# A change to a kernel

A Trainium2 kernel in raw Bass. Each change is traced through the code before it is run; then its result is given, and at the end why.

## The inputs

From the reference program:

~~~python
D_MODEL = 1024
BATCH = 1
SEQ = 512
DEPTH = 1
CHUNK = 64
Q_BLOCK = 128
PLE_DIM = 256
D_MIX = D_MODEL
D_ATTN = D_MIX // 2
D_CONV = D_MIX - D_ATTN
N_HEADS_A = 4
HEAD_DIM_V = D_ATTN // N_HEADS_A
HEAD_DIM_QK = HEAD_DIM_V // 2
CONV_WIDTH = 3
N_IN_PARTS = 8
D_IN = 4 * D_ATTN + 4 * D_CONV
EPS = 1e-6
SUBLN_EPS = 1e-5
DEPTH_2 = 2
N_MIXERS = 2
FOURIER_GROUPS = 4
FOURIER_GROUP_DIM = D_MODEL // FOURIER_GROUPS
RET_HEADS = 4
RET_QK_DIM = D_MODEL // RET_HEADS
RET_V_DIM = 2 * RET_QK_DIM
RET_CHUNK = 128
ROPE_BASE = 10000.0
D_FF = -(-8 * D_MODEL // (3 * 256)) * 256
_drawn_inputs = setup_inputs
def setup_inputs(seed=0):
    out = dict(first_inputs(seed))
    for name, value in second_inputs(seed + 1).items():
        if name != "x":
            out[name + "_2"] = value
    return out
def setup_inputs(seed=0):
    import zlib
    import numpy as np
    out = dict(_drawn_inputs(seed))
    spreads = {}
    factors = {'lambda_k1': 4.164,
     'lambda_q2': 4.39,
     'subln_gain': 6.354,
     'post_norm_gain': 4.275,
     'ple_norm_gain': 7.597,
     'b_ada_2': 5.312,
     'norm_mix_g_2': 44.333,
     'norm_ffn_g_2': 8.0,
     'final_norm_g_2': 8.049,
     'b_ada_final_2': 4.289}
    for name, (base, spread) in spreads.items():
        noise = np.random.default_rng([zlib.crc32(name.encode()), seed]).standard_normal(out[name].shape)
        drawn = base * np.exp(spread * noise) if base else spread * noise
        out[name] = __import__('jax').numpy.asarray(drawn.astype(out[name].dtype))
    for name, factor in factors.items():
        out[name] = (out[name] * factor).astype(out[name].dtype)
    return out
~~~

## The kernel

This version passes the check below. Parts that the changes do not touch are left out, as marked.

~~~python
import concourse.bass as bass
from concourse import mybir
from contextlib import ExitStack
P = 128
S = 512
D = 1024
KD = D // P
NH = 4
FF = 2816
FT = FF // P
NF = S // 2 + 2
HALF = (12, FT - 12)
# ... lines 13 to 28 left out
for _name, _n in (("pre", KD), ("post", KD), ("ple", KD), ("final", KD), ("subln", 1), ("conv", 3 * NH),
                  ("c", KD), ("b_ada", N_ADA * KD), ("mix", 2 * KD), ("ffn", 2 * KD), ("lam", 4 * 64),
                  ("slope", NH), ("ident", P)):
# ... lines 32 to 43 left out
CH = {}
_c = 0
for _name, _n in (("body", 8 * NH), ("out", 8), ("ple", 2), ("gate", 8), ("dft1", 1), ("dft2", 2), ("fout", 8),
# ... lines 47 to 49 left out
    CH[_name] = _c
    _c += _n
N_LOAD = _c
N_CHUNK = N_LOAD + 2
TI = {}
_c = 0
for _name, _n in (("body", 8 * NH), ("out", 8), ("ple", 8), ("gate", 8), ("dft1", 8), ("dft2", 8), ("fout", 8),
# ... lines 57 to 59 left out
    TI[_name] = _c
    _c += _n
# ... lines 62 to 67 left out
for _name, _order in (("fout", (4, 3, 0, 1, 2, 5, 6, 4)), ("down0a", (4, 5, 0, 1, 2, 3, 4, 5)), ("down0b", (4, 5, 0, 1, 2, 3, 4, 5)),
                      ("down1a", (4, 5, 0, 1, 2, 3, 4, 5)), ("down1b", (4, 5, 0, 1, 2, 3, 4, 5))):
    for _m, _b in enumerate(_order):
        BANK[TI[_name] + _m] = _b
BANK[TI["dft1"] + 7], BANK[TI["dft2"]] = BANK[TI["dft1"] + 1], BANK[TI["dft1"]]
for _t in range(TI["ret"], TI["up1a"]):
    BANK[_t] = (_t - TI["ret"]) % 7
for _b in BANK:
    TURN.append(_turns[_b])
# ... lines 77 to 83 stand in the diff
    _c += _n
class At:
    def __init__(self, i=None, **per):
        self.i, self.per = i, per
    def __call__(self, kind, n):
        return n if self.i is None else self.i * self.per[kind] + n
    def pieces(self, c):
        return QUARTERS * c if self.i is None else self.i * (QUARTERS * self.per["chunk"]) + QUARTERS * c
class Head(At):
    def __call__(self, kind, n):
        ahead = self.per[kind] if kind in ("aux", "four", "three", "one", "sixteen") else 0
# ... lines 95 to 97 left out
def build(nc, W, ADA, XT, PT, COLS, DIST, ROPE, DECAY, OUT):
# ... lines 99 to 101 left out
    with ctx:
        def sb(name, shape, dt=fp32):
            return ctx.enter_context(nc.sbuf_tensor(name, shape, dt))
        def sem(name):
            return ctx.enter_context(nc.semaphore(name))
# ... lines 107 to 110 left out
        ada_acc = sb("ada_acc", [P, 1024])
        X = sb("X", [P, KD, S])
        a_hi = sb("a_hi", [P, KD, S], f32r)
        a_lo = sb("a_lo", [P, KD, S], f32r)
# ... lines 115 to 122 left out
        ones = ones_r[:, :].bitcast(fp32)
        small = sb("small", [P, 72])
        mod_rows = sb("mod_rows", [P, (N_ADA + 1) * KD])
        mod = mod_rows[:, KD:]
        gs = sb("gs", [P, 5 * KD])
# ... lines 128 to 132 left out
        aux = banks[:, 7, :]
# ... lines 134 to 146 left out
        ada_col = small[:, 64:72]
# ... lines 148 to 158 left out
        MIX, E = area(0, 8), area(8, 8)
        PV = scr[:, 16 * S:18 * S]
        XH, XL = b_hi, b_lo
# ... lines 162 to 177 left out
        EDGE_W = area(4, 2).rearrange("p k s -> p (k s)")
# ... lines 179 to 192 left out
        raw_in = [sem(f"raw_in{s}") for s in range(RING)]
        whi = sem("whi")
        wlo = sem("wlo")
        w_used = sem("w_used")
        ada_in = [sem(f"ada_in{s}") for s in range(ADA_RING)]
        ada_sum, ada_folded = sem("ada_sum"), sem("ada_folded")
        ada_moved, ada_made = sem("ada_moved"), sem("ada_made")
        x_in = [sem(f"x_in{m}") for m in range(KD)]
        first_in, first_hi, rest_in, start_hi = sem("first_in"), sem("first_hi"), sem("rest_in"), sem("start_hi")
        cols_in, p_in, dist_in, rope_in, dec_in = (
            sem(n) for n in ("cols_in", "p_in", "dist_in", "rope_in", "dec_in"))
        const = sem("const")
        link_s = sem("dve_link")
        tile_ready, raw_ready, z_ready = sem("tile_ready"), sem("raw_ready"), sem("z_ready")
        pre_sum = sem("pre_sum")
        bank_read = [sem(f"bank_read{b}") for b in range(7)]
        aux_ready, aux_free = sem("aux_ready"), sem("aux_free")
        sq_ready, sq_added, r_ready = sem("sq_ready"), sem("sq_added"), sem("r_ready")
        res_done = sem("res_done")
        h_ready, h_hi, a_ready = sem("h_ready"), sem("h_hi"), sem("a_ready")
        lam_in, lam_e = sem("lam_in"), sem("lam_e")
        qk_scaled, qk_high = sem("qk_scaled"), sem("qk_high")
        za_t, sc_ready, sc_read, nm_ready, ex_ready, w_ready = (
            sem(n) for n in ("za_t", "sc_ready", "sc_read", "nm_ready", "ex_ready", "w_ready"))
        o_sum_hi, o_sum_lo = sem("o_sum_hi"), sem("o_sum_lo")
        v_hi, wt_hi, pv_ready, o_copied, o_sq, o_r, o_out, mix_hi, mix_ready = (
            sem(n) for n in ("v_hi", "wt_hi", "pv_ready", "o_copied", "o_sq", "o_r", "o_out", "mix_hi",
                             "mix_ready"))
        zc_t, cv_out = sem("zc_t"), sem("cv_out")
        y_sum, y_rest, sum_hi, sum_lo = (sem(n) for n in ("y_sum", "y_rest", "sum_hi", "sum_lo"))
        p_hi, p_ready = sem("p_hi"), sem("p_ready")
        x_new, xg_hi, xg_ready, e_ready = (sem(n) for n in ("x_new", "xg_hi", "xg_ready", "e_ready"))
        gt_s, xh, xl, shift_hi, shift_ready = (
# ... lines 226 to 233 stand in the diff
            sem(n) for n in ("half_h", "half_hi", "half_a", "half_scaled", "half_done", "fin"))
        hid_t, hid_hi, hid_ready = (sem(n) for n in ("hid_t", "hid_hi", "hid_ready"))
        signs, mid_ready, z_mirrored, z_sum, sine_done = (
            sem(n) for n in ("signs", "mid_ready", "z_mirrored", "z_sum", "sine_done"))
        x_scaled, x_done = sem("x_scaled"), sem("x_done")
        rot, rot_hi, rot_ready, v_mean, vv_hi, v_ready, gg_t, pd, pd_hi, y_sq, y_qs, y_r, y_f, y_hi, y_ready = (
            sem(n) for n in ("rot", "rot_hi", "rot_ready", "v_mean", "vv_hi", "v_ready", "gg_t", "pd", "pd_hi",
                             "y_sq", "y_qs", "y_r", "y_f", "y_hi", "y_ready"))
        out_done, e_ln, post_ln = sem("out_done"), sem("e_ln"), sem("post_ln")
# ... lines 243 to 252 left out
        NORMS = dict(pre=0, post=1, ple=2, four=3, ffn0=4, rnorm=5, ffn1=6, final=7)
        def col(name, n=0, k=1):
            return cols[:, COL[name] + n:COL[name] + n + k]
# ... lines 256 to 258 left out
        front_tile = {4: TI["fout"] + 1, 6: TI["retout"], 7: TI["down1b"] + 2}
# ... lines 260 to 264 left out
        def embedding_square(m):
            return banks[:, BANK[TI["ple"] + 6 + m % 2], :] if m else sqsum[:, :]
# ... lines 267 to 272 left out
        def read_out(ins, t):
            ins.then_inc(bank_read[BANK[t]], 1)
        def wait_read(eng, at, t):
            eng.wait_ge(bank_read[BANK[t]], at("bank", TURN[t] + 1))
        flat = At()
        @block.sync
        def _(sp):
# ... lines 280 to 285 left out
            def load_ada(at, a, first=False):
                if not first:
                    sp.wait_ge(ada_sum, at("ada", a - ADA_RING + 1))
# ... lines 289 to 332 left out
            sp.wait_ge(edge_zero, 1)
            r0, step = CH["fout"] + 2, P // NH
            for g in range(NH - 1):
                sp.dma_start(EDGE_W[step * g:step * g + 1, 0:S], W[r0 + g][0:1, S:2 * S]).then_inc(edge_in, 16)
            pairs = W[r0 + NH - 1][0:1, :].rearrange("o (m two j) -> o m two j", two=2, j=P)
            sp.dma_start(EDGE_W[step * (NH - 1):step * (NH - 1) + 1, 0:S].rearrange("o (m j) -> o m j", j=P),
                         pairs[:, :, 1, :]).then_inc(edge_in, 16)
            for m in range(NH, KD):
                pairs = W[r0 + m][0:1, :].rearrange("o (g two j) -> o g two j", two=2, j=P)
                for g in range(NH):
                    sp.dma_start(EDGE_W[step * g:step * g + 1, m * P:(m + 1) * P],
                                 pairs[:, g, 1, :]).then_inc(edge_in, 16)
# ... lines 345 to 359 left out
        def _(pool):
            def lo_part(at, c, first=False):
                pool.wait_ge(whi, at("chunk", c + 1))
                for q in range(QUARTERS):
                    part = slice(q * QW, (q + 1) * QW)
                    pool.tensor_tensor(w_lo[:, c % RING, part], w_raw[:, c % RING, part],
                                       w_hi[:, c % RING, part].bitcast(fp32), ALU.subtract).then_inc(wlo, 1)
            for c in range(2):
                for q in range(QUARTERS):
# ... lines 369 to 371 left out
                    pool.tensor_tensor(w_lo[:, c, part], w_raw[:, c, part], w_hi[:, c, part].bitcast(fp32),
                                       ALU.subtract).then_inc(wlo, 1)
            for c in range(2, 4):
                lo_part(flat, c)
            def lo_parts(first, last):
                n = (last - first) // 4
                with pool.Fori(0, n) as i:
                    at = At(i, chunk=4)
                    for s in range(4):
                        lo_part(at, first + s)
                for c in range(first + 4 * n, last):
                    lo_part(flat, c)
            lo_parts(4, CH["fout"])
            pool.wait_ge(xl, KD)
            pool.memset(EDGE_W, 0.0).then_inc(edge_zero, 1)
            for n in range(2):
                c = CH["fout"] + n
                even, odd = fout_blocks(n, 0), fout_blocks(n, 1)
                pool.wait_ge(raw_in[c % RING], 16 * (c // RING + 1))
                pool.memset(odd[0:1, :], 0.0).then_inc(even_sum, 1)
                pool.wait_ge(even_sum, 3 * n + 1)
                pool.tensor_tensor(even, even, odd, ALU.add).then_inc(even_sum, 1)
                pool.wait_ge(even_sum, 3 * n + 2)
# ... lines 395 to 401 stand in the diff
            def split_w(at, c, first=False, free=False):
                if c >= N_LOAD:
                    return
                if at.i is None and 0 <= c - CH["fout"] < KD:
                    act.wait_ge(w_sum, c - CH["fout"] + 1)
                else:
                    act.wait_ge(raw_in[c % RING], at("slot", 16 * (c // RING + 1)))
                if not first and not free:
                    act.wait_ge(w_used, at("chunk", c - RING + 1))
                act.activation(w_hi[:, c % RING, :], w_raw[:, c % RING, :], ACT.Copy).then_inc(whi, 1)
# ... lines 412 to 416 left out
            def rsqrt(u, n, eps, done, at=flat):
                act.preload_act_table_set("natural_log_exp_and_others")
                act.wait_ge(aux_ready, at("aux", u + 1))
                act.activation(rinv[:, :], aux, ACT.Ln, bias=eps, scale=1.0 / n).then_inc(aux_free, 1)
                act.wait_ge(aux_free, at("aux", u + 1))
                act.activation(rinv[:, :], rinv[:, :], ACT.Exp, scale=-0.5).then_inc(done, 1)
            def vector(g):
                return lambda m: mod[:, KD * g + m:KD * g + m + 1]
# ... lines 425 to 431 stand in the diff
                ins.then_inc(ada_moved, 1)
            def split_squares(v):
                for n, m in enumerate(SPLIT[v]):
                    act.wait_ge(half_read, SPLIT_AT[v] + n + 1)
                    if v == 4:
                        wait_read(act, flat, front_tile[v] + n)
                    act.activation(front_of(v, m), X[:, m, FRONT], ACT.Square).then_inc(half_sq, 1)
# ... lines 439 to 442 left out
            def front_rsqrt(v):
                act.wait_ge(half_stats, v - 3)
                act.activation(rinv[:, FRONT], aux[:, FRONT], ACT.Ln, bias=eps6, scale=1.0 / D).then_inc(half_ln, 1)
                act.wait_ge(half_ln, v - 3)
                act.activation(rinv[:, FRONT], rinv[:, FRONT], ACT.Exp, scale=-0.5).then_inc(half_r, 1)
            def back_rsqrt(u):
                act.wait_ge(aux_ready, u + 1)
                act.activation(rinv[:, BACK], aux[:, BACK], ACT.Ln, bias=eps6, scale=1.0 / D).then_inc(aux_free, 1)
                act.wait_ge(aux_free, u + 1)
                act.activation(rinv[:, BACK], rinv[:, BACK], ACT.Exp, scale=-0.5).then_inc(r_ready, 1)
            def split_norm(v, a, u, t0, shift, c):
                def hi(m, part):
                    act.activation(a_hi[:, m, part], normed_of(m, part), ACT.Identity,
# ... lines 456 to 488 left out
            def halves(c):
                if c:
                    act.activation(w_hi[:, c, 0:HT * 2], w_raw[:, c, 0:HT * 2], ACT.Copy).then_inc(first_hi, 1)
                act.wait_ge(raw_in[c], 16)
                act.activation(w_hi[:, c, HT * 2:], w_raw[:, c, HT * 2:], ACT.Copy).then_inc(whi, 1)
            for m in range(KD):
                act.wait_ge(x_in[m], 16)
                act.activation(a_hi[:, m, :], X[:, m, :], ACT.Identity, bias=zero,
                               scale=col("pre", m)).then_inc(h_hi, 1)
# ... lines 498 to 514 left out
            act.wait_ge(aux_ready, AUX["pre"] + 1)
            act.activation(RPRE, aux, ACT.Ln, bias=eps6, scale=1.0 / D).then_inc(aux_free, 1)
            act.wait_ge(aux_free, AUX["pre"] + 1)
            act.activation(RPRE, RPRE, ACT.Exp, scale=-0.5).then_inc(r_ready, 1)
            act.activation(ctanh, col("c", 0, KD), ACT.Tanh, scale=0.5).then_inc(lam_e, 1)
# ... lines 520 to 526 left out
            def weights_hi(at, b):
                n = (b + 1) * P
                act.wait_ge(aux_ready, at("aux", AUX["body"] + 1 + b + 1))
                src = aux[:, 0:min(n, 3 * P)].rearrange("p (s q) -> p s q", q=P)
                ins = act.activation(query_block(b_hi, b), src, ACT.Copy)
                if b == 3:
                    ins = act.activation(key_rows(b_hi)[:, key_row(3)], aux[:, 3 * P:S], ACT.Copy)
                ins.then_inc(wt_hi, 1)
            with act.Fori(0, NH) as i:
                at = At(i, chunk=8, slot=32, tile=8, bank=2, aux=6, unit=4, one=1, two=2, eight=8, vector=1)
                split_w(at, c0 + 4)
                for n in range(2):
                    act.wait_ge(qk_scaled, at("two", n + 1))
                    act.activation(qk_hi[n], banks[:, BANK[t0 + n], :], ACT.Copy).then_inc(qk_high, 1)
# ... lines 541 to 543 left out
                act.activation(tmp[:, 1, :], banks[:, 3, :], ACT.Tanh, scale=0.5).then_inc(za_t, 1)
                exps(at, 0)
                act.wait_ge(aux_ready, at("aux", AUX["body"] + 1))
                act.activation(b_hi[:, 8, :], aux, ACT.Copy).then_inc(v_hi, 1)
# ... lines 548 to 560 left out
                act.activation(tmp[:, 1, :], banks[:, 3, :], ACT.Tanh, scale=0.5).then_inc(zc_t, 1)
# ... lines 562 to 567 left out
                act.activation(b_hi[:, bass.ds(i + 4, 1), :].rearrange("p a s -> p (a s)"), tmp[:, 0, :], ACT.Copy,
                               scale=0.5).then_inc(mix_hi, 1)
# ... lines 570 to 572 left out
                act.activation(b_hi[:, bass.ds(i, 1), :].rearrange("p a s -> p (a s)"), tmp[:, 0, :],
                               ACT.Copy).then_inc(mix_hi, 1)
            act.dma_start(PV, PT).then_inc(p_in, 16)
            c0, t0 = CH["out"], TI["out"]
            for n in range(8):
# ... lines 578 to 581 left out
                if n == 2:
                    act.wait_ge(p_in, 16)
                    act.activation(b_hi[:, 8:10, :].rearrange("p k s -> p (k s)"), PV, ACT.Copy).then_inc(p_hi, 1)
# ... lines 585 to 594 left out
            def x_high(m):
                act.wait_ge(x_new, m + 1)
                act.activation(a_hi[:, m, :], X[:, m, :], ACT.Copy).then_inc(xg_hi, 1)
# ... lines 598 to 600 left out
            act.wait_ge(aux_ready, AUX["post"] + 1)
            act.activation(rinv[:, :], aux, ACT.Ln, bias=eps6, scale=1.0 / D).then_inc(post_ln, 1)
            act.wait_ge(post_ln, 1)
            act.activation(aux, rinv[:, :], ACT.Exp, scale=-0.5).then_inc(r_ready, 1)
# ... lines 605 to 619 left out
            def sum_high():
                act.wait_ge(sq_added, added(2) + 7)
                act.activation(b_hi[:, 10, :], sqsum[:, :], ACT.Copy).then_inc(sum_hi, 1)
# ... lines 623 to 630 left out
            def gate_tile(m):
                wait_tile(act, flat, t0 + m)
                bank = banks[:, BANK[t0 + m], :]
                act.activation(bank, bank, ACT.Tanh, scale=0.5).then_inc(gt_s, 1)
            def gate_post(m):
# ... lines 636 to 638 left out
                for dst, src in ((XH[:, m, 0:MID], X[:, m, 0:MID]), (XH[:, m, MID:S], X[:, m, S - 1:MID - 1:-1])):
                    ins = act.activation(dst, src, ACT.Identity, bias=zero, scale=gs[:, KD + m:KD + m + 1])
                if m:
                    ins.then_inc(xh, 1)
                else:
                    read_out(ins, t0)
            for n in range(8):
                if n not in (0, 1, 3, 7):
                    split_w(flat, c0 + n + 4)
                if n == 0:
# ... lines 649 to 651 left out
                    act.activation(alternating[:, NF - 2:NF], ones[0:1, 0:2], ACT.Copy).then_inc(signs, 1)
                if n == 1:
                    act.activation(shift_hl[:, :, 0], mod[:, 0:KD], ACT.Copy, scale=float(S)).then_inc(shift_hi, 1)
                    act.preload_act_table_set("natural_log_exp_and_others")
                    act.wait_ge(aux_ready, AUX["ple"] + 1)
                    act.activation(rinv[:, :], aux, ACT.Ln, bias=eps6, scale=1.0 / D).then_inc(e_ln, 1)
                    act.wait_ge(e_ln, 1)
                    act.activation(aux, rinv[:, :], ACT.Exp, scale=-0.5).then_inc(r_ready, 1)
# ... lines 660 to 671 left out
            act.wait_ge(aux_ready, AUX["four"] + 1)
            act.activation(rcol[:, :], aux[:, 0:TB], ACT.Ln, bias=eps6, scale=1.0 / D).then_inc(aux_free, 1)
            act.wait_ge(aux_free, AUX["four"] + 1)
            act.activation(rcol[:, :], rcol[:, :], ACT.Exp, scale=-0.5).then_inc(r_ready, 1)
            act.wait_ge(r_ready, NORMS["four"] + 1)
            c0, t1 = CH["dft1"], TI["dft1"]
            def mirrored(g):
                wait_tile(act, flat, t1 + 2 * g + 1)
                src, dst = banks[:, BANK[t1 + 2 * g + 1], :], FM[:, g % 2, :]
                act.activation(dst[:, 2 * P:S], src[:, 2 * P:S], ACT.Identity, bias=zero, scale=rcol[:, 3:4])
                if g == 0:
                    act.wait_ge(mid_ready, 1)
                act.activation(dst[:, 0:2 * P], src[:, 0:2 * P], ACT.Identity, bias=zero, scale=r_mid)
                act.activation(half_hi_row[0:1, 2 * P * g:2 * P * g + P + 1], src[0:1, 0:P + 1], ACT.Identity,
                               bias=zero[0:1], scale=rcol[0:1, 2:3]).then_inc(z_mirrored, 1)
            def sums_hi(g):
                act.wait_ge(z_sum, g + 1)
                act.activation(a_hi[:, 2 * g, :], banks[:, BANK[t1 + 2 * g], :], ACT.Copy).then_inc(z_hi, 1)
# ... lines 690 to 694 left out
            sums_hi(NH - 1)
            c0, t0 = CH["dft2"], TI["dft2"]
            def sine_high(g):
                act.wait_ge(sine_done, g + 1)
                act.activation(b_hi[:, 2 * g + 1, 0:2 * P], banks[:, BANK[t0 + 2 * g], 0:2 * P], ACT.Identity,
                               scale=but0, bias=zero).then_inc(sine_hi, 1)
            def cosine_high(g):
# ... lines 702 to 734 stand in the diff
            split_w(flat, c0 + 7)
            residual_squares(4, t0, (3, 4))
            split_w(flat, c0 + 8)
            residual_squares(4, t0, (5,))
            split_w(flat, c0 + 9)
            def up_body(at, c, t, j, g=None):
                for n in range(2):
                    if n == 1 and g is not None:
                        ada_move(g, at)
                    split_w(at, c + 2 * n + 4)
                    wait_tile(act, at, t + 2 * n)
                    act.activation(T2[:, n, :], banks[:, BANK[t + 2 * n], :], ACT.Tanh, scale=0.5).then_inc(hid_t, 1)
# ... lines 747 to 752 left out
                    act.activation(dst, HD[:, n, :], ACT.Copy, scale=0.5).then_inc(hid_hi, 1)
            def swiglu(layer, v, t0):
                split_norm(4 + 2 * layer, 1 + 2 * layer, AUX[f"ffn{layer}"], t0, vector(6 * layer + 3),
                           CH[f"up{layer}a"])
                for part, n_hid in zip("ab", HALF):
                    c, t = CH[f"up{layer}{part}"], TI[f"up{layer}{part}"]
# ... lines 759 to 762 left out
                    if layer == 0 and first:
                        for k in range(1, n_hid // 2):
                            up_body(flat, c + 4 * k, t + 4 * k, j + 2 * k, 5 if k == 3 else None)
                        ada_move(6)
# ... lines 767 to 799 left out
            def keys_queries(at, c, t):
# ... lines 801 to 806 left out
                for n in range(4):
                    act.wait_ge(rot, at("four", n + 1))
                    act.activation(b_hi[:, n, :], RT[:, 1 + 2 * (n % 2), :], ACT.Copy).then_inc(rot_hi, 1)
            def head(at, c, t):
                for n in range(3):
                    split_w(at, c + n + 4)
                for n in range(5):
                    if n < 4:
                        wait_tile(act, at, t + n)
                        if n >= 2:
                            act.wait_ge(v_ready, at("four", n - 1))
                        read_out(act.activation(VR[:, n % 2, :], banks[:, BANK[t + n], :], ACT.Copy,
                                                accum_out=vsum[:, n:n + 1]), t + n)
                    if n:
                        act.wait_ge(v_mean, at("four", n))
# ... lines 822 to 825 left out
                def gate(n, tt):
                    wait_tile(act, at, tt)
                    act.activation(RT[:, n, :], banks[:, BANK[tt], :], ACT.Tanh, scale=0.5).then_inc(gg_t, 1)
                gate(0, t)
                for n in range(4):
                    act.wait_ge(pd, at("four", n + 1))
                    act.activation(b_hi[:, 8 + n, :], tmp[:, n % 2, :], ACT.Copy).then_inc(pd_hi, 1)
# ... lines 833 to 842 left out
                act.activation(b_hi[:, 4, :], sqsum[:, :], ACT.Copy).then_inc(y_sum, 1)
                rsqrt(AUX["ret"], 4 * P, eps6, y_r, at)
                gate(2, t + 10)
                def y_high(n):
                    act.wait_ge(y_f, at("four", n + 1))
                    act.activation(b_hi[:, 8 + n, :], Y[:, n, :], ACT.Copy, scale=0.5).then_inc(y_hi, 1)
# ... lines 849 to 876 left out
            def finish(m, rooted, part, done):
                act.wait_ge(rooted, m // 2 + 1)
                act.activation(X[:, m, part], X[:, m, part], ACT.Identity, bias=vector(12)(m),
                               scale=gs[:, m:m + 1]).then_inc(done, 1)
# ... lines 881 to 886 left out
            back_rsqrt(AUX["final"])
# ... lines 888 to 892 left out
        def _(dve):
            linked = [0]
            def link(ins, at=flat):
                linked[0] += 1
                ins.then_inc(link_s, 1)
                dve.wait_ge(link_s, at("link", linked[0]))
            steps = [0]
            def ada(at=flat, k=1):
                for _ in range(k):
# ... lines 902 to 905 left out
                    src = ada_raw[:, a % ADA_RING, :]
                    if f == 0:
                        ins = dve.tensor_scalar(ada_acc[:, :], src, cact[:, 0:1], None, ALU.mult)
                    else:
                        dve.wait_ge(ada_sum, at("ada", a))
                        ins = dve.scalar_tensor_tensor(out=ada_acc[:, :], in0=src, scalar=cact[:, f:f + 1],
                                                       in1=ada_acc[:, :], op0=ALU.mult, op1=ALU.add)
# ... lines 913 to 919 stand in the diff
                    dst = mod_rows[:, bass.ds(at("eight", KD * (g + 1)), KD)]
                    b = cols[:, bass.ds(at("eight", COL["b_ada"] + KD * g), KD)]
                link(dve.tensor_reduce(ada_col, quads.rearrange("p (f b) -> p f b", b=4), AX.X, ALU.add), at)
                dve.tensor_tensor(dst, ada_col, b, ALU.add).then_inc(ada_made, 1)
            def ada_fold(g, at=flat):
                turned, part, _ = turned_home(g)
                dve.wait_ge(ada_sum, at("ada", KD * (g + 1)))
                link(dve.transpose(turned, ada_acc[:, :]), at)
                dve.tensor_reduce(part, turned.rearrange("p (j q) -> p j q", q=32), AX.X, ALU.add).then_inc(ada_folded, 1)
# ... lines 929 to 935 left out
            def add_sums(m, tokens, sums, gate):
                x = X[:, m, tokens]
                return dve.scalar_tensor_tensor(out=x, in0=banks[:, BANK[TI["fout"] + m], sums], scalar=gate[:, m:m + 1],
                                                in1=x, op0=ALU.mult, op1=ALU.add)
            g_plus, g_minus = mod[:, 2 * KD:3 * KD], gs[:, 0:KD]
            half = S // 2
            def fourier_front(m):
                wait_tile(dve, flat, TI["fout"] + m)
                link(add_sums(m, FRONT, slice(0, half), g_plus))
                return add_sums(m, slice(1, half), slice(half + 1, S), g_plus)
            def fourier_back(m):
                link(add_sums(m, BACK, slice(half, 0, -1), g_plus))
                return add_sums(m, slice(half + 1, S), slice(S - 1, half, -1), g_minus)
            def fourier_tile(m):
                t = TI["fout"] + m
                wait_tile(dve, flat, t)
                for ins in (add_sums(m, FRONT, slice(0, half), g_plus), add_sums(m, BACK, slice(half, 0, -1), g_plus)):
                    ins.then_inc(link_s, 1)
                dve.wait_ge(link_s, linked[0] + 1)
                add_sums(m, slice(1, half), slice(half + 1, S), g_plus)
                linked[0] += 2
                dve.wait_ge(link_s, linked[0])
                ins = add_sums(m, slice(half + 1, S), slice(S - 1, half, -1), g_minus)
                if m:
                    ins.then_inc(res_done, 1)
                else:
                    read_out(ins, t)
            def row_sums(n):
                c = CH["fout"] + n
                even, odd = fout_blocks(n, 0), fout_blocks(n, 1)
                dve.wait_ge(raw_in[c % RING], 16 * (c // RING + 1))
                dve.wait_ge(w_sum, n)
                link(dve.scalar_tensor_tensor(out=even, in0=odd, scalar=but0, in1=even, op0=ALU.mult, op1=ALU.add))
                dve.scalar_tensor_tensor(out=odd, in0=odd, scalar=twice_but0, in1=even, op0=ALU.mult,
                                         op1=ALU.subtract).then_inc(w_sum, 1)
# ... lines 971 to 1010 left out
            def split_norm(name, v, a, shift, t0, g, gain_of):
# ... lines 1012 to 1019 left out
                def lo(m, part):
# ... lines 1021 to 1023 left out
                    dve.scalar_tensor_tensor(out=a_lo[:, m, part], in0=normed_of(m, part), scalar=shift(m),
                                             in1=a_hi[:, m, part].bitcast(fp32), op0=ALU.add,
                                             op1=ALU.subtract).then_inc(done, 1)
# ... lines 1027 to 1069 left out
            def scale_columns(n, gain, g):
                link(dve.scalar_tensor_tensor(out=gs[:, KD * n:KD * n + KD], in0=mod[:, KD * g:KD * g + KD],
                                              scalar=1.0, in1=gain, op0=ALU.add, op1=ALU.mult))
            def residual(at, t, m, g, kept=False):
                wait_tile(dve, at, t)
                ins = dve.scalar_tensor_tensor(out=X[:, m, :], in0=banks[:, BANK[t], :],
# ... lines 1076 to 1097 left out
                dve.scalar_tensor_tensor(out=a_lo[:, m, :], in0=X[:, m, :], scalar=col("pre", m),
                                         in1=a_hi[:, m, :].bitcast(fp32), op0=ALU.mult,
                                         op1=ALU.subtract).then_inc(a_ready, 1)
# ... lines 1101 to 1122 left out
            link(dve.tensor_scalar(gple, col("ple", 0, KD), 0.5, None, ALU.mult))
# ... lines 1124 to 1152 left out
            def weights_lo(at, b):
# ... lines 1154 to 1156 left out
                ins = dve.tensor_tensor(query_block(b_lo, b), src, query_block(b_hi, b).bitcast(fp32), ALU.subtract)
                if b == 3:
                    last = key_row(3)
                    ins = dve.tensor_tensor(key_rows(b_lo)[:, last], aux[:, 3 * P:S],
# ... lines 1161 to 1257 left out
            for n in range(8):
# ... lines 1259 to 1266 left out
                if n == 2:
                    dve.wait_ge(p_hi, 1)
                    dve.tensor_tensor(b_lo[:, 8:10, :].rearrange("p k s -> p (k s)"), PV,
                                      b_hi[:, 8:10, :].rearrange("p k s -> p (k s)").bitcast(fp32),
                                      ALU.subtract).then_inc(p_ready, 1)
            t1 = TI["ple"]
            def xg_lo(m):
                dve.wait_ge(xg_hi, m + 1)
                dve.tensor_tensor(a_lo[:, m, :], X[:, m, :], a_hi[:, m, :].bitcast(fp32),
                                  ALU.subtract).then_inc(xg_ready, 1)
            dve.wait_ge(r_ready, 2)
            for m in range(KD):
                wait_read(dve, flat, t0 + m)
                ins = dve.tensor_tensor(tmp[:, m % 2, :], MIX[:, m, :], aux, ALU.mult)
                if m < KD - 1:
                    link(ins)
                else:
                    ins.then_inc(aux_free, 1)
                    dve.wait_ge(aux_free, AUX["post"] + 1)
                dve.scalar_tensor_tensor(out=X[:, m, :], in0=tmp[:, m % 2, :], scalar=col("post", m), in1=X[:, m, :],
                                         op0=ALU.mult, op1=ALU.add).then_inc(x_new, 1)
# ... lines 1288 to 1296 left out
            dve.tensor_tensor(b_lo[:, 10, :], sqsum[:, :], b_hi[:, 10, :].bitcast(fp32),
                              ALU.subtract).then_inc(sum_lo, 1)
            t0 = TI["gate"]
            dve.wait_ge(r_ready, 3)
            dve.wait_ge(ada_made, NH + 1)
# ... lines 1302 to 1304 left out
            for m in range(KD):
                ins = dve.scalar_tensor_tensor(out=E[:, m, :], in0=E[:, m, :], scalar=gple[:, m:m + 1], in1=aux,
                                               op0=ALU.mult, op1=ALU.mult)
                ins.then_inc(*((e_ready, 1) if m < KD - 1 else (aux_free, 1)))
            dve.wait_ge(shift_hi, 1)
            dve.scalar_tensor_tensor(out=shift_hl[:, :, 1], in0=mod[:, 0:KD], scalar=float(S),
                                     in1=shift_hl[:, :, 0].bitcast(fp32), op0=ALU.mult,
                                     op1=ALU.subtract).then_inc(shift_ready, 1)
            def xg_low(m):
# ... lines 1314 to 1317 left out
                for n, src in enumerate((X[:, m, 0:MID], X[:, m, S - 1:MID - 1:-1])):
                    part = slice(MID, S) if n else slice(0, MID)
                    ins = dve.scalar_tensor_tensor(out=XL[:, m, part], in0=src, scalar=gs[:, KD + m:KD + m + 1],
                                                   in1=XH[:, m, part].bitcast(fp32), op0=ALU.mult, op1=ALU.subtract)
                ins.then_inc(xl, 1)
# ... lines 1323 to 1333 left out
            for m in range(KD):
                bank = banks[:, BANK[t0 + m], :]
                dve.wait_ge(gt_s, m + 1)
                dve.wait_ge(*((e_ready, m + 1) if m < KD - 1 else (aux_free, AUX["ple"] + 1)))
# ... lines 1338 to 1346 left out
            dve.wait_ge(r_ready, NORMS["four"] + 1)
# ... lines 1348 to 1350 left out
            def token_pairs(g):
                dve.wait_ge(z_mirrored, g + 1)
                low, high = banks[:, BANK[td + 2 * g], :], banks[:, BANK[td + 2 * g + 1], :]
                for h in range(2):
                    for first, last, op in ((0, P + 1, ALU.add), (P + 1, 2 * P, ALU.subtract)):
                        part = slice(2 * P * h + first, 2 * P * h + last)
                        ins = dve.scalar_tensor_tensor(out=low[:, part], in0=low[:, part], scalar=rcol[:, h:h + 1],
                                                       in1=FM[:, g % 2, part], op0=ALU.mult, op1=op)
                ins.then_inc(z_sum, 1)
                row = slice(2 * P * g, 2 * P * g + P + 1)
                read_out(dve.scalar_tensor_tensor(out=half_lo_row[0:1, row], in0=high[0:1, 0:P + 1],
                                                  scalar=rcol[0:1, 2:3], in1=half_hi_row[0:1, row].bitcast(fp32),
                                                  op0=ALU.mult, op1=ALU.subtract), td + 2 * g + 1)
            def sums_lo(g):
                dve.wait_ge(z_hi, g + 1)
                read_out(dve.tensor_tensor(a_lo[:, 2 * g, :], banks[:, BANK[td + 2 * g], :],
                                           a_hi[:, 2 * g, :].bitcast(fp32), ALU.subtract), td + 2 * g)
# ... lines 1368 to 1371 left out
            dve.wait_ge(aux_ready, AUX["fshift"] + 1)
            first, edge = (aux[:, 2 * NH * n:2 * NH * (n + 1)].rearrange("p (g n) -> p g n", n=2) for n in range(2))
            link(dve.tensor_reduce(corr[:, 0:NH], first, AX.X, ALU.add))
            link(dve.tensor_copy(corr[:, NH:2 * NH], corr[:, 0:NH]))
            dve.tensor_reduce(corr[0:1, NH:2 * NH], edge[0:1], AX.X, ALU.add).then_inc(aux_free, 1)
            sums_lo(NH - 1)
            dve.wait_ge(aux_free, AUX["fshift"] + 1)
            t0 = TI["dft2"]
            def sine_low(g):
                t = t0 + 2 * g
                dve.wait_ge(sine_hi, g + 1)
                read_out(dve.scalar_tensor_tensor(out=b_lo[:, 2 * g + 1, 0:2 * P], in0=banks[:, BANK[t], 0:2 * P],
                                                  scalar=but0, in1=b_hi[:, 2 * g + 1, 0:2 * P].bitcast(fp32),
                                                  op0=ALU.mult, op1=ALU.subtract), t)
            def cosine_fix(g):
                t = t0 + 2 * g + 1
                wait_tile(dve, flat, t)
                sums = banks[:, BANK[t], :]
                dve.memset(sums[:, EVEN - 1:EVEN], 0.0)
                dve.tensor_tensor(sums[:, 0:1], sums[:, 0:1], corr[:, g:g + 1], ALU.add).then_inc(cos_fixed, 1)
            def cosine_low(g):
                t = t0 + 2 * g + 1
# ... lines 1394 to 1412 stand in the diff
            dve.memset(aux[rows, EVEN - 1:EVEN], 0.0)
            dve.tensor_tensor(aux[rows, 0:1], aux[rows, 0:1], shift_edge[rows, :], ALU.add).then_inc(edge_fixed, 1)
            cosine_fix(3)
            dve.wait_ge(edge_hi_made, 1)
# ... lines 1417 to 1437 stand in the diff
            fourier_tile(3)
            add_full(4, t0, 2)
            fourier_tile(4)
# ... lines 1441 to 1446 stand in the diff
                    dve.wait_ge(hid_t, at("hid", j + n + 1))
                    g, u = t + 2 * n, t + 2 * n + 1
                    read_out(dve.scalar_tensor_tensor(out=SG[:, n, :], in0=T2[:, n, :], scalar=1.0,
                                                      in1=banks[:, BANK[g], :], op0=ALU.add, op1=ALU.mult), g)
                    wait_tile(dve, at, t + 2 * n + 1)
                    wait_read(dve, at, t + 2 * n)
                    read_out(dve.tensor_tensor(HD[:, n, :], SG[:, n, :], banks[:, BANK[u], :], ALU.mult), u)
                    dve.wait_ge(hid_hi, at("hid", j + n + 1))
# ... lines 1455 to 1459 left out
                    dve.scalar_tensor_tensor(out=lo, in0=HD[:, n, :], scalar=0.5, in1=hi.bitcast(fp32),
                                             op0=ALU.mult, op1=ALU.subtract).then_inc(hid_ready, 1)
                    ada(at, steps_of_ada)
            def swiglu(layer, v, a_in, with_ada, t_in, g_in):
                g0 = 6 * layer
                split_norm(f"ffn{layer}", v - 1, a_in, vector(g0 + 3), t_in, g_in, gain(2 + 2 * layer))
                for part, n_hid in zip("ab", HALF):
# ... lines 1467 to 1471 left out
                    if with_ada and first:
                        for k in range(1, n_hid // 2):
                            if k in (3, 5):
                                ada_fold(4 + k // 2)
                            up_body(flat, t + 4 * k, j + 2 * k, 2)
                            if k in (3, 5):
                                ada_collect(4 + k // 2)
                        ada(k=4)
                        ada_fold(7)
# ... lines 1481 to 1514 left out
                    elif layer == 0:
                        dve.wait_ge(ada_made, 9)
# ... lines 1517 to 1529 left out
            def rotate(at, t):
                def rot_lo(n):
                    dve.wait_ge(rot_hi, at("four", n + 1))
                    dve.tensor_tensor(b_lo[:, n, :], RT[:, 1 + 2 * (n % 2), :], b_hi[:, n, :].bitcast(fp32),
                                      ALU.subtract).then_inc(rot_ready, 1)
                for n in range(2):
# ... lines 1536 to 1541 left out
                    if n:
                        dve.wait_ge(rot_ready, at("four", 1))
                    link(dve.tensor_tensor(RT[:, 1, :], x2, SIN, ALU.mult), at)
                    dve.tensor_tensor(RT[:, 1, :], RT[:, 0, :], RT[:, 1, :], ALU.subtract).then_inc(rot, 1)
# ... lines 1546 to 1548 left out
                    if n:
                        dve.wait_ge(rot_ready, at("four", 2))
# ... lines 1551 to 1554 left out
            def gate(at, n, tt):
                dve.wait_ge(gg_t, at("four", n + 1))
                read_out(dve.scalar_tensor_tensor(out=GG[:, n, :], in0=RT[:, n, :], scalar=1.0,
                                                  in1=banks[:, BANK[tt], :], op0=ALU.add, op1=ALU.mult), tt)
            def head(at, t):
                for n in range(5):
# ... lines 1561 to 1564 left out
                    if n:
                        dve.wait_ge(vv_hi, at("four", n))
                        dve.scalar_tensor_tensor(out=b_lo[:, 3 + n, :], in0=VR[:, (n - 1) % 2, :],
                                                 scalar=vmean[:, n - 1:n], in1=b_hi[:, 3 + n, :].bitcast(fp32),
                                                 op0=ALU.add, op1=ALU.subtract).then_inc(v_ready, 1)
# ... lines 1570 to 1572 left out
                def score_lo(n):
                    dve.wait_ge(pd_hi, at("four", n + 1))
# ... lines 1575 to 1676 left out
        def _(pe):
# ... lines 1678 to 1952 left out
            def rinv_columns():
                wait_read(pe, flat, TI["gate"] + KD - 1)
                pe.wait_ge(aux_free, AUX["four"])
                for tt in range(TB):
                    mm = pe.matmul(aux[:, tt:tt + 1], rinv[:, tt * P:(tt + 1) * P], ones[:, 0:1], start=True, stop=True)
                mm.then_inc(aux_ready, 1)
            def shift_columns():
                pe.wait_ge(shift_ready, 1)
                pe.wait_ge(aux_free, AUX["fshift"])
# ... lines 1962 to 1996 left out
            shift_columns().then_inc(aux_ready, 1)
# ... lines 1998 to 2037 left out
            def edge_sums():
                pe.wait_ge(aux_free, AUX["edge"])
                step = P // NH
                out = aux[0:step * (NH - 1) + 1, 0:NF]
                for h in range(2):
                    o = 2 * P * h + P
                    rows = slice(o, o + step * (step * (NH - 1)) + 1, step)
                    zh, zl = (b[:, :, :].rearrange("p k s -> p (k s)")[:, rows] for b in (a_hi, a_lo))
# ... lines 2046 to 2049 left out
                middle_token(out, slice(P, P + step * (P // NH * (NH - 1)) + 1, step)).then_inc(aux_ready, 1)
            def fourier_out(t0, ts):
                seen, opened = set(), set()
                for k, m in gemm_order(KD, KD):
# ... lines 2054 to 2072 left out
                    if k == KD - 1:
                        if m == 0:
                            pe.wait_ge(aux_free, AUX["edge"] + 1)
                            pe.wait_ge(edge_w, 1)
                        hi, lo = (edge_rows(a, m) for a in (a_hi, a_lo))
                        out = bank[:, 0:EVEN]
                        pe.matmul(out, lo, edge_hi, start=False, stop=False)
                        mm = pe.matmul(out, hi, edge_lo, start=False, stop=False)
# ... lines 2081 to 2086 stand in the diff
            for g in range(NH - 1):
                sine_sums(g)
                cosine_sums(g)
            sine_sums(NH - 1)
            edge_sums()
            cosine_sums(NH - 1)
            pos[0] = CH["fout"]
            fourier_out(TI["fout"], TI["dft2"])
            def swiglu(layer, a_in, with_ada, v, t_in):
                for part, n_hid in zip("ab", HALF):
                    c, t = CH[f"up{layer}{part}"], TI[f"up{layer}{part}"]
# ... lines 2098 to 2119 left out
                    pos[0] = CH[f"down{layer}{part}"]
# ... lines 2121 to 2143 left out
            def head(at, t):
# ... lines 2145 to 2148 left out
                for s in range(TB):
                    wait_bank(at, ts + s)
                    if s == 0:
                        pe.wait_ge(rot_ready, at("four", 4))
# ... lines 2153 to 2160 left out
                pe.wait_ge(v_ready, at("four", 4))
# ... lines 2162 to 2179 left out
            with pe.Fori(0, NH - 1) as i:
                at, prev = Head(i, **PER), At(i, **PER)
                gemm(at, t0, 4, range(KD), rhs_a)
                gemm(at, t0 + 4, KD, range(4), lambda k: rhs_b(8 + k),
                     lambda k: pe.wait_ge(y_ready, prev("four", k + 1)))
# ... lines 2185 to 2235 left out
def tables():
# ... lines 2237 to 2239 left out
    scale = (S * 256) ** -0.5
# ... lines 2241 to 2278 left out
        np.broadcast_to(lam, (P, 256)), np.broadcast_to(slopes, (P, NH)), np.eye(P, dtype=np.float32),
# ... lines 2280 to 2290 left out
~~~

## The check

Each version is built for the chip and then run in the instruction-level simulator with its race detector on. The run must end, and the outputs must be finite and agree with the reference within bounds. A version can fail by a data race, a semaphore race, a deadlock, NaN or inf, wrong values, a read of memory that it has not written, or a refusal by the build. The simulator fills memory that was never written with NaN and refuses most reads of bytes that still belong to an earlier tile.

## Change 1, to the kernel above

~~~diff
--- before.py
+++ after.py
@@ -77,7 +77,7 @@
     _turns[_b] += 1
 AUX = {}
 _c = 0
-for _name, _n in (("pre", 1), ("body", 6 * NH), ("post", 1), ("ple", 1), ("four", 1), ("fshift", 1), ("edge", 1),
+for _name, _n in (("pre", 1), ("body", 6 * NH), ("post", 1), ("ple", 1), ("four", 1), ("fshift", 1), ("edge", 1), ("ffn_mod", 1),
                   ("ffn0", 1), ("rnorm", 1),
                   ("ret", NH), ("ffn1", 1), ("final", 1)):
     AUX[_name] = _c
@@ -226,8 +226,8 @@
             sem(n) for n in ("gt_s", "xh", "xl", "shift_hi", "shift_ready"))
         z_hi, sine_hi, cos_fixed, cos_hi, edge_fixed, edge_hi_made, edge_shift = (
             sem(n) for n in ("z_hi", "sine_hi", "cos_fixed", "cos_hi", "edge_fixed", "edge_hi_made", "edge_shift"))
-        edge_zero, edge_in, edge_w_hi, edge_w, w_sum, even_sum = (
-            sem(n) for n in ("edge_zero", "edge_in", "edge_w_hi", "edge_w", "w_sum", "even_sum"))
+        edge_zero, edge_in, edge_w_hi, edge_w, w_sum, even_sum, gate_negated = (
+            sem(n) for n in ("edge_zero", "edge_in", "edge_w_hi", "edge_w", "w_sum", "even_sum", "gate_negated"))
         half_ready, half_read, half_sq, half_sum, half_stats, half_ln, half_r = (
             sem(n) for n in ("half_ready", "half_read", "half_sq", "half_sum", "half_stats", "half_ln", "half_r"))
         half_h, half_hi, half_a, half_scaled, half_done, fin = (
@@ -395,7 +395,13 @@
                 pool.tensor_tensor(odd, odd, odd, ALU.add).then_inc(even_sum, 1)
                 pool.wait_ge(even_sum, 3 * n + 3)
                 pool.tensor_tensor(odd, odd, even, ALU.subtract).then_inc(w_sum, 1)
-            lo_parts(CH["fout"], N_LOAD)
+            lo_part(flat, CH["fout"])
+            pool.wait_ge(edge_w_hi, 1)
+            for n in range(2):
+                ins = pool.tensor_tensor(a_lo[:, 1 + 2 * n, :], EDGE_W[:, n * S:(n + 1) * S],
+                                         a_hi[:, 1 + 2 * n, :].bitcast(fp32), ALU.subtract)
+            ins.then_inc(edge_w, 1)
+            lo_parts(CH["fout"] + 1, N_LOAD)
         @block.scalar
         def _(act):
             act.dma_start(cols[:, early_cols], COLS[:, early_cols]).then_inc(cols_in, 16)
@@ -425,7 +431,7 @@
             def ada_move(g, at=flat):
                 _, part, quads = turned_home(g)
                 quads = quads.rearrange("p (f b) -> p f b", b=4)
-                act.wait_ge(ada_folded, at("vector", g + 2))
+                act.wait_ge(ada_folded, at("vector", g + 2 if g < 4 else g + 1))
                 for b in range(4):
                     for q in range(4):
                         ins = act.activation(quads[32 * q:32 * q + 32, :, b], part[32 * b:32 * b + 32, q:32:4], ACT.Copy)
@@ -702,33 +708,33 @@
                 act.wait_ge(cos_fixed, g + 1)
                 act.activation(b_hi[:, 2 * g, 0:EVEN], banks[:, BANK[t0 + 2 * g + 1], 0:EVEN],
                                ACT.Copy).then_inc(cos_hi, 1)
+            act.activation(gs[:, 0:KD], mod[:, 2 * KD:3 * KD], ACT.Copy, scale=-1.0).then_inc(gate_negated, 1)
             sine_high(0)
             act.wait_ge(aux_free, AUX["fshift"] + 1)
             for g in range(NH):
                 step = P // NH
                 ins = act.activation(shift_edge[step * g:step * g + 1, :], corr[0:1, NH + g:NH + g + 1], ACT.Copy)
             ins.then_inc(edge_shift, 1)
+            sine_high(1)
             cosine_high(0)
-            sine_high(1)
+            sine_high(2)
+            cosine_high(1)
             split_w(flat, c0 + 3, free=True)
-            cosine_high(1)
-            sine_high(2)
             cosine_high(2)
+            act.wait_ge(edge_in, 16 * (NH + NH * NH))
+            act.activation(a_hi[:, 1, :], EDGE_W[:, 0:S], ACT.Copy)
+            act.activation(a_hi[:, 3, :], EDGE_W[:, S:2 * S], ACT.Copy).then_inc(edge_w_hi, 1)
             sine_high(3)
             act.wait_ge(edge_fixed, 1)
             step = P // NH * (NH - 1) + 1
             act.activation(edge_hi[0:step, :], aux[0:step, 0:EVEN], ACT.Copy).then_inc(edge_hi_made, 1)
+            cosine_high(3)
             split_w(flat, c0 + 4)
-            cosine_high(3)
-            act.wait_ge(edge_in, 16 * (NH + NH * NH))
-            act.activation(a_hi[:, 1, :], EDGE_W[:, 0:S], ACT.Copy)
-            act.activation(a_hi[:, 3, :], EDGE_W[:, S:2 * S], ACT.Copy).then_inc(edge_w_hi, 1)
             split_w(flat, c0 + 5)
             c0, t0 = CH["fout"], TI["fout"]
             act.preload_act_table_set("natural_log_exp_and_others")
             split_w(flat, c0 + 4)
             split_w(flat, c0 + 5)
-            ada_move(4)
             residual_squares(4, t0, (0, 1))
             split_w(flat, c0 + 6)
             residual_squares(4, t0, (2,))
@@ -913,7 +919,7 @@
                     ins.then_inc(ada_sum, 1)
             def ada_collect(g, at=flat):
                 _, _, quads = turned_home(g)
-                dve.wait_ge(ada_moved, at("vector", g + 2))
+                dve.wait_ge(ada_moved, at("vector", g + 2 if g < 4 else g + 1))
                 if at.i is None:
                     dst, b = mod[:, KD * g:KD * g + KD], col("b_ada", KD * g, KD)
                 else:
@@ -1394,19 +1400,18 @@
                 dve.wait_ge(cos_hi, g + 1)
                 read_out(dve.tensor_tensor(b_lo[:, 2 * g, 0:EVEN], banks[:, BANK[t], 0:EVEN],
                                            b_hi[:, 2 * g, 0:EVEN].bitcast(fp32), ALU.subtract), t)
-            link(dve.tensor_scalar(g_minus, g_plus, -1.0, None, ALU.mult))
             rows = slice(0, P // NH * (NH - 1) + 1)
-            row_sums(2)
+            cosine_fix(0)
             sine_low(0)
-            cosine_fix(0)
+            cosine_fix(1)
             sine_low(1)
             cosine_low(0)
-            cosine_fix(1)
+            cosine_fix(2)
             sine_low(2)
             cosine_low(1)
-            cosine_fix(2)
+            row_sums(2)
+            cosine_low(2)
             sine_low(3)
-            cosine_low(2)
             row_sums(3)
             dve.wait_ge(aux_ready, AUX["edge"] + 1)
             dve.wait_ge(edge_shift, 1)
@@ -1417,21 +1422,13 @@
             dve.tensor_tensor(edge_lo[rows, :], aux[rows, 0:EVEN], edge_hi[rows, :].bitcast(fp32),
                               ALU.subtract).then_inc(aux_free, 1)
             cosine_low(3)
-            dve.wait_ge(edge_w_hi, 1)
-            for n in range(2):
-                ins = dve.tensor_tensor(a_lo[:, 1 + 2 * n, :], EDGE_W[:, n * S:(n + 1) * S],
-                                        a_hi[:, 1 + 2 * n, :].bitcast(fp32), ALU.subtract)
-            ins.then_inc(edge_w, 1)
             t0 = TI["fout"]
             row_sums(4)
             row_sums(5)
-            ada_fold(4)
+            dve.wait_ge(gate_negated, 1)
             fourier_tile(0)
             fourier_tile(1)
             row_sums(6)
-            ada_collect(4)
-            dve.wait_ge(ada_made, 6)
-            scale_columns(2, col("ffn", 0, KD), 4)
             fourier_tile(2)
             add_full(4, t0, 1)
             row_sums(7)
@@ -1441,6 +1438,12 @@
             add_full(4, t0, 3)
             fourier_tile(5)
             add_full(4, t0, 4)
+            dve.wait_ge(aux_ready, AUX["ffn_mod"] + 1)
+            dve.tensor_copy(ada_col, aux[:, 0:KD]).then_inc(aux_free, 1)
+            dve.wait_ge(aux_free, AUX["ffn_mod"] + 1)
+            dve.tensor_tensor(mod[:, 4 * KD:5 * KD], ada_col, col("b_ada", 4 * KD, KD), ALU.add).then_inc(ada_made, 1)
+            dve.wait_ge(ada_made, 6)
+            scale_columns(2, col("ffn", 0, KD), 4)
             front_end(4, t0, 2)
             def up_body(at, t, j, steps_of_ada=0):
                 for n in range(2):
@@ -2081,6 +2084,11 @@
                         if m in SPLIT[4]:
                             mm.then_inc(half_ready, 1)
                         pe.matmul(out, hi, edge_hi, start=False, stop=True).then_inc(tile_ready, 1)
+                pe.wait_ge(aux_free, AUX["ffn_mod"])
+                pe.wait_ge(ada_sum, 5 * KD)
+                for m in range(KD):
+                    mm = pe.matmul(aux[:, m:m + 1], ada_acc[:, m * P:(m + 1) * P], ones[:, 0:1], start=True, stop=True)
+                mm.then_inc(aux_ready, 1)
                 pe.wait_ge(aux_free, AUX["ffn0"])
                 pe.wait_ge(half_sum, SPLIT_AT[4] + len(SPLIT[4]))
                 pe.matmul(aux[:, FRONT], ones, sqsum[:, FRONT], start=True, stop=True).then_inc(half_stats, 1)
~~~

### Trace

1. Hunks in order.
- AUX gains `("ffn_mod", 1)` between edge and ffn0, so ffn0 and later use counts shift by one.
- New semaphore `gate_negated`.
- Pool does `lo_part` for fout 0, waits `edge_w_hi`, writes `a_lo[:, 1, :]` and `a_lo[:, 3, :]`, increments `edge_w`, then does the remaining lo parts.
- `ada_move` and `ada_collect` wait for one less from group 4 on.
- ACT writes `gs[:, 0:KD]`. The sine, cosine and split order changes, and the copies of EDGE_W into `a_hi[:, 1, :]` and `a_hi[:, 3, :]` move up before `sine_high(3)`. `ada_move(4)` goes.
- DVE loses the g_minus op, the a_lo edge ops and `ada_fold(4)`/`ada_collect(4)`. Its dft2 order changes, and group 4 is now read from `aux`.
- PE makes eight one-column matmuls of `ada_acc` into `aux` after the fout loop.

2. Aux counts. The new use waits `pe.wait_ge(aux_free, AUX["ffn_mod"])`, which the edge use's increment (`edge_lo ... then_inc(aux_free, 1)`) meets. One `then_inc(aux_ready, 1)` follows, then one `aux_free` from `tensor_copy`. ffn0 then waits `AUX["ffn0"]` = ffn_mod + 1. One increment per use, so the counts hold.

3. Ada counts. The gate section waits `ada_made, NH + 1` = 5, so five collects precede group 4. The old `ada_move(4)` waited for `ada_folded` 6. With group 4 not folded, group 5's fold brings `ada_folded` to 6 = g + 1, which agrees. `ada_made` still gets its sixth increment, from the new `tensor_tensor`. This closes.

4. Is the matmul the same sum? The old path transposed 32x32 blocks, reduced, and moved `part[32 * b:32 * b + 32, q:32:4]` to partitions 32q. Partition 32q + r, entry f, holds ada_acc column 128f + 32q + r summed over partitions. The new `ada_acc[:, m * P:(m + 1) * P]` against a column of ones puts column 128m + p on partition p. These are the same values. Each column starts its own group and nothing accumulates, so cleared written-bits do no harm.

5. Is `ada_acc` stable? PE waits `ada_sum` 5 * 8 = 40, the count the old `ada_fold(4)` waited for. Group 5's first overwrite is in `up_body`, after DVE's wait for `aux_ready` of ffn_mod. Ordered both ways.

6. `gs[:, 0:KD]`. ACT reads `mod[:, 2 * KD:3 * KD]`. DVE waited `ada_made` 5 before the gate section and later incremented `z_sum`, on which ACT waited in `sums_hi`. DVE waits `gate_negated` before `fourier_tile(0)`. Closed as far as the printed lines go.

7. Can the new dft2 order deadlock? PE makes s0 c0 s1 c1 s2 c2 s3 edge c3. DVE's `cosine_fix(0)` and `cosine_fix(1)` need only PE tiles, apart from `sine_low(0)`, which needs `sine_high(0)`. `cosine_low(0)` needs ACT's third step, which needs `cos_fixed` 1, already made. `sine_low(2)` needs `sine_high(2)`, which follows `cosine_high(0)`. `cosine_low(2)` needs `cos_fixed` 3, made before it. `edge_fixed` needs `edge_sums` and `edge_shift`, both earlier on their engines. No cycle here.

8. Can Pool's wait on `edge_w_hi` close a cycle? It needs ACT's edge copies, which need `edge_in` from SP, after `edge_zero`, which Pool gave before. ACT's `split_w(flat, c0 + 3, free=True)` is fout + 1, waiting `w_sum` 2 from Pool's two trips, also earlier. Whether SP stands behind a ring load that needs fout + 1's lo part before issuing the edge loads lies in left-out lines, so that stays open.

9. Moved writes of `a_hi[:, 1, :]` and `a_hi[:, 3, :]`: who else touches those bytes then? The sums use `a_hi[:, 2 * g, :]`, even blocks. But `edge_sums` reads `rows = slice(o, o + step * (step * (NH - 1)) + 1, step)` of `a_hi` and `a_lo` flattened as "p (k s)". With step = 128 / 4 = 32 and h = 0, o = 128, and the slice runs 128, 160, ... to 3200. That is 32 * 96 / 32 + 1 = 97 columns, matching `out = aux[0:step * (NH - 1) + 1, 0:NF]`, 97 partitions.

10. Columns 512 to 1023 are block k = 1, and 128 + 32 * 12 = 512 is the first one read there. Columns 1536 to 2047 are block k = 3, and 128 + 32 * 44 = 1536 is read too. The useful rows 0, 32, 64 and 96 are columns 128, 1152, 2176 and 3200, in even blocks. The other rows are fillers, but PE still reads their bytes. For h = 1, o = 384 and the same holds.

11. Is the ACT write ordered after that read? Before the change, the copies stood after `act.wait_ge(edge_fixed, 1)`. `edge_fixed` comes from DVE after `aux_ready` at `AUX["edge"] + 1`, the increment on the last edge matmul, so the old order was closed. Now the last waits before the copies are `cosine_high(2)` with `cos_fixed` 3, and `edge_in`. `cos_fixed` 3 follows PE's `cosine_sums(2)`. PE's order is then `sine_sums(NH - 1)`, `edge_sums()`, `cosine_sums(NH - 1)`, so `edge_sums` is still ahead. `edge_in` comes from DMAs behind `edge_zero`, which follows `xl` and says nothing about dft2.

12. Does anything order the other way, making PE read after the write? `edge_sums` opens with `pe.wait_ge(aux_free, AUX["edge"])`, met by the fshift correction long before. Four lines inside it are left out, but a wait there on `edge_w_hi` would be new, and the diff adds none. The printed PE wait made for these copies is `edge_w` in `fourier_out`, after `edge_sums`. The Trainium skill's architecture overview says the engines run in parallel and order themselves only through semaphores, so ACT's write and PE's read are unordered.

13. Pool repeats the fault. It writes `a_lo[:, 1, :]` and `a_lo[:, 3, :]` after only `edge_w_hi`, while `zl` of `edge_sums` reads the same strided columns of `a_lo`. Previously DVE wrote them after its own wait for `aux_ready` at edge + 1.

14. Would values suffer? Filler rows of `edge_hi` and `edge_lo` meet rows of EDGE_W that the memset left at zero, so finite garbage there should vanish. The numbers would likely agree, but the check runs a race detector.

15. EDGE_W reuse: fout tile 0 cannot finish before PE's `edge_w` wait, and the DVE and ACT work behind that tile inherits the order. Closed on the printed lines.

16. Ranking. The ACT write to `a_hi[:, 1, :]` and `a_hi[:, 3, :]` against PE's `edge_sums` read lacks an ordering edge on every schedule, and comes first. The Pool write to `a_lo` follows. The SP cycle is only an open possibility. The forecast is a data race.

Verdict before the run: it fails with a data race (chance of passing: 7 in 100).

### Result

The version failed with a data race.

~~~text
RaceCondition: Single-core race (core 0)
WRITE(a_hi) without proper synchronization with prior op READ(a_hi) which is PE instruction #1581, but this WRITE is only synchronized with PE instructions through #1572.
Prior Instruction I-6033 :  PE Matmult out=[dt.float32@banks_set+3584:[[4096, 97], [1, 258]]] in=[dt.float32r@w_hi_set:[[4096, 128], [1, 258]], dt.float32r@a_hi_set+128:[[4096, 128], [32, 97]]] start_tensor_calc=False stop_tensor_calc=False tile_size=(128, 128) tile_position=(0, 0) 
Current Instruction I-1199 : ACT Activation wait:S[edge_in]>=320 out=[dt.float32r@a_hi_set+512:[[4096, 128], [1, 512]]] in=[dt.float32@scr_set+2048:[[9216, 128], [1, 512]], 0, 1, 0] func=ActivationFunctionType.Copy 
~~~

## Trying a fix

Step 11 found it: I-1199 is the first EDGE_W copy, writing `a_hi` at 512; I-6033 is a 97-column `edge_sums` read, PE #1581 against #1572 ordered. Restoring the copies after `cosine_high(3)` supplies `edge_fixed`; Pool's `a_lo` write, step 13, inherits it through `edge_w_hi`.

~~~diff
--- before.py
+++ after.py
@@ -722,7 +722,4 @@
             split_w(flat, c0 + 3, free=True)
             cosine_high(2)
-            act.wait_ge(edge_in, 16 * (NH + NH * NH))
-            act.activation(a_hi[:, 1, :], EDGE_W[:, 0:S], ACT.Copy)
-            act.activation(a_hi[:, 3, :], EDGE_W[:, S:2 * S], ACT.Copy).then_inc(edge_w_hi, 1)
             sine_high(3)
             act.wait_ge(edge_fixed, 1)
@@ -730,4 +727,7 @@
             act.activation(edge_hi[0:step, :], aux[0:step, 0:EVEN], ACT.Copy).then_inc(edge_hi_made, 1)
             cosine_high(3)
+            act.wait_ge(edge_in, 16 * (NH + NH * NH))
+            act.activation(a_hi[:, 1, :], EDGE_W[:, 0:S], ACT.Copy)
+            act.activation(a_hi[:, 3, :], EDGE_W[:, S:2 * S], ACT.Copy).then_inc(edge_w_hi, 1)
             split_w(flat, c0 + 4)
             split_w(flat, c0 + 5)
~~~

PE's last edge matmul raises `aux_ready`, DVE waits for it before `edge_fixed`, and ACT waits for that before the copies, so both the `a_hi` and the `a_lo` writes follow the reads. Pool now waits longer before the lo part of fout 1, but nothing printed ahead of the copies needs that part. The remaining risk is a second fault in the `ffn_mod` path or around ACT's write to `gs`, where lines are left out. Chance of passing: 80 in 100.

The patched version passed the check.

The pass bears out that the copies were too early; the patched version was not run on a chip. It cures the fault: ACT's write and, through `edge_w_hi`, Pool's now follow the last edge matmul. It gives up one part of the change, the copies ahead of `sine_high(3)`. Directly after the `edge_hi_made` increment would also stand behind `edge_fixed`, but that place was not run.

## Why change 1 failed

The rule is the message's own: a write must be synchronized with the prior read of the same bytes. Before the change ACT's program order protected these blocks, since both copies stood after the wait for `edge_fixed`.

Results on a chip would likely survive (not run). The useful columns lie in even blocks; the overwritten ones feed only filler rows, which meet rows of `EDGE_W` left at zero.

The trace in hindsight. The forecast was right. Steps 9 to 12 decided it: the strided walk enters block 1, and `cos_fixed` 3 reaches only PE's `cosine_sums(2)`, which stands before `edge_sums`.

Step 7's "ACT's third step" holds only among the sine and cosine calls: the `gs` copy and the `shift_edge` copies also stand before `cosine_high(0)`; no cycle follows either way. Step 13's "after only `edge_w_hi`" leaves out Pool's earlier waits, such as `whi` in `lo_part`; that one does not cover `edge_sums`, so its conclusion stands.

Step 13's second race, Pool on `a_lo`, was never reported. Step 8's SP doubt rested on left-out lines; the patched version ran to its end, so no such cycle stands there.

To carry over. When a write into reused blocks is moved earlier past a semaphore wait, list every access on other engines that must still meet the old bytes, the filler columns of strided reads included, and check that a remaining wait orders the write after each of them.
